# A change to a kernel

A Trainium2 kernel in raw Bass. Each change is traced through the code before it is run; then its result is given, and at the end why.

## The inputs

From the reference program:

~~~python
D_MODEL = 1024
BATCH = 1
SEQ = 1024
DEPTH = 2
DEC_BATCH = 8
DEC_SEQ = 16
PAST_LEN = 256
CHUNK = 64
N_EVEN = (DEPTH + 1) // 2
N_ODD = DEPTH // 2
EPS = 1e-6
F32 = jnp.float32
FOX_HEADS = 8
FOX_HEAD_DIM = 64
FOX_WIDTH = FOX_HEADS * FOX_HEAD_DIM
FOX_QBLOCK = 128
FOX_F_BIAS = 4.0
ML_HEADS = 4
ML_HEAD_DIM = 128
ML_WIDTH = ML_HEADS * ML_HEAD_DIM
ML_CONV = 4
ML_F_BIAS = 3.0
GLA_HEADS = 4
GLA_DK = 128
GLA_DV = 256
GLA_KW = GLA_HEADS * GLA_DK
GLA_VW = GLA_HEADS * GLA_DV
GLA_RANK = 16
GLA_TAU = 16.0
D_FF = 4 * D_MODEL
EVEN_SPLITS = (FOX_WIDTH, FOX_WIDTH, FOX_WIDTH, FOX_HEADS,
               2 * ML_WIDTH, ML_WIDTH, ML_WIDTH, ML_HEADS, ML_HEADS)
EVEN_IN = 3 * FOX_WIDTH + FOX_HEADS + 4 * ML_WIDTH + 2 * ML_HEADS
ODD_SPLITS = (GLA_KW, GLA_KW, GLA_VW, GLA_VW, GLA_RANK)
ODD_IN = 2 * GLA_KW + 2 * GLA_VW + GLA_RANK
kernel_name = "fox_mlstm_gla_streaming_step"
_drawn_inputs = setup_inputs
def setup_inputs(seed: int = 0) -> dict:
    key = jax.random.key(seed)
    ks = iter(jax.random.split(key, 32))
    def nrm(shape, scale=1.0):
        return jax.random.normal(next(ks), shape, F32) * scale
    D = D_MODEL
    return {
        "x_prompt": nrm((BATCH, SEQ, D)),
        "x_sample": nrm((DEC_BATCH, DEC_SEQ, D)),
        "cache_fox_k": nrm((N_EVEN, DEC_BATCH, PAST_LEN, FOX_HEADS, FOX_HEAD_DIM)),
        "cache_fox_v": nrm((N_EVEN, DEC_BATCH, PAST_LEN, FOX_HEADS, FOX_HEAD_DIM)),
        "cache_fox_logf": jax.nn.log_sigmoid(FOX_F_BIAS + nrm((N_EVEN, DEC_BATCH, PAST_LEN, FOX_HEADS))),
        "state_mlstm_c": nrm((N_EVEN, DEC_BATCH, ML_HEADS, ML_HEAD_DIM, ML_HEAD_DIM), 0.5),
        "state_mlstm_n": nrm((N_EVEN, DEC_BATCH, ML_HEADS, ML_HEAD_DIM), 0.5),
        "state_mlstm_m": nrm((N_EVEN, DEC_BATCH, ML_HEADS)),
        "state_mlstm_conv": nrm((N_EVEN, DEC_BATCH, ML_CONV - 1, 2 * ML_WIDTH)),
        "state_gla_s": nrm((N_ODD, DEC_BATCH, GLA_HEADS, GLA_DK, GLA_DV)),
        "norm_mix": 1.0 + nrm((DEPTH, D), 0.05),
        "norm_ffn": 1.0 + nrm((DEPTH, D), 0.05),
        "norm_final": 1.0 + nrm((D,), 0.05),
        "w_in_even": nrm((N_EVEN, D, EVEN_IN), D ** -0.5),
        "b_fox_f": FOX_F_BIAS + nrm((N_EVEN, FOX_HEADS), 0.5),
        "conv_w_ml": nrm((N_EVEN, ML_CONV, 2 * ML_WIDTH), ML_CONV ** -0.5),
        "conv_b_ml": nrm((N_EVEN, 2 * ML_WIDTH), 0.02),
        "b_ml_i": nrm((N_EVEN, ML_HEADS), 0.1),
        "b_ml_f": ML_F_BIAS + nrm((N_EVEN, ML_HEADS), 0.5),
        "g_ml": 1.0 + nrm((N_EVEN, ML_WIDTH), 0.05),
        "w_in_odd": nrm((N_ODD, D, ODD_IN), D ** -0.5),
        "w_gla_a2": nrm((N_ODD, GLA_RANK, GLA_KW), GLA_RANK ** -0.5),
        "b_gla_a": nrm((N_ODD, GLA_KW), 0.02),
        "g_gla": 1.0 + nrm((N_ODD, GLA_VW), 0.05),
        "w_out": nrm((DEPTH, D, D), D ** -0.5),
        "w_ff1": nrm((DEPTH, D, D_FF), D ** -0.5),
        "w_ff2": nrm((DEPTH, D_FF, D), D_FF ** -0.5),
    }
def setup_inputs(seed=0):
    import zlib
    import numpy as np
    out = dict(_drawn_inputs(seed))
    spreads = {}
    factors = {'cache_fox_logf': 2.783, 'b_gla_a': 5.824, 'g_gla': 3.23}
    for name, (base, spread) in spreads.items():
        noise = np.random.default_rng([zlib.crc32(name.encode()), seed]).standard_normal(out[name].shape)
        drawn = base * np.exp(spread * noise) if base else spread * noise
        out[name] = __import__('jax').numpy.asarray(drawn.astype(out[name].dtype))
    for name, factor in factors.items():
        out[name] = (out[name] * factor).astype(out[name].dtype)
    return out
~~~

## The kernel

This version passes the check below. Parts that the changes do not touch are left out, as marked.

~~~python
from contextlib import ExitStack
import numpy as np
import concourse.bass as bass
from concourse import mybir
F32 = mybir.dt.float32
F32R = mybir.dt.float32r
ALU = mybir.AluOpType
ACT = mybir.ActivationFunctionType
AX = mybir.AxisListType
P = 128
D = 1024
KC = D // P
SEQ, NSEQ, STEP, PAST = 1024, 8, 16, 256
T = SEQ + NSEQ * STEP
NT = T // P
PT = SEQ // P
GN = T // 3
FH, FD = 8, 64
MH, MD = 4, 128
GH, GK, GV = 4, 128, 256
TAPS = 4
FF = 4 * D
SLAB = 2048
COLS = 256
EPS = 1e-6
BIG = 1e30
TAU = 16.0
LEVELS = [64, 32, 16, 8, 4, 2, 1]
UNIT = 4672
# ... lines 30 to 32 left out
C_ID, C_MQ, C_MC, C_MB, C_ONE, C_MW, C_IND, C_C16 = 0, 128, 256, 384, 512, 640, 880, 888
# ... lines 34 to 43 left out
    wide = np.full((P, 240), -BIG, np.float32)
# ... lines 45 to 48 left out
    sel = np.zeros((P, 8, P), np.float32)
# ... lines 50 to 68 left out
def streaming_step(nc, i, o, scratch, park_mo, park_mv, park_gv, park_cb):
    ctx = ExitStack()
    with ctx:
        def sb(name, shape):
            return ctx.enter_context(nc.sbuf_tensor(name, shape, F32))
        def sem(name):
            return ctx.enter_context(nc.semaphore(name))
# ... lines 76 to 79 left out
        def span(start, end, of=pairs):
            q = start // (2 * UNIT)
            assert end <= (q + 1) * 2 * UNIT
            return of[q][:, start - q * 2 * UNIT:end - q * 2 * UNIT]
        raw = sb("raw", [P, 2, SLAB])
        at_split = -(-nc.sbuf_base // 32) * 32
        lend = sb("lend", [P, 4 * SLAB])
        split = nc.alloc_sbuf_tensor_at("split", [P, 2, 2, SLAB], F32R, offset=at_split)
        masks = sb("masks", [P, C_N])
        sel = sb("sel", [P, 8, P])
        spare = sb("spare", [P, 2048])
# ... lines 91 to 96 left out
        ps = ctx.enter_context(nc.psum_tensor("ps", [P, 8, 512], F32))
# ... lines 98 to 102 left out
        def unit(k, n=4608, at=0):
            return span(k * UNIT + at, k * UNIT + at + n)
        def fm(k, chunks=4):
            return unit(k, chunks * T).rearrange("p (c t) -> p c t", c=chunks)
        def tm(k, width):
            return unit(k, NT * width).rearrange("p (n w) -> p n w", n=NT)
        def mask(c, n=P):
            return masks[:, c:c + n]
        ident = mask(C_ID)
# ... lines 112 to 115 left out
        lfT = few(NT * 8).rearrange("p (n h) -> p n h", n=NT)
        ssum, rstd = few(NT), few(NT)
        eps = few(1)
        stat = few(32)
        conv_w = params[:, 0:32].rearrange("p (j c) -> p j c", j=TAPS)
        conv_b, g_ml, b_gla, g_gla = params[:, 32:40], params[:, 40:44], params[:, 44:48], params[:, 48:56]
        pe_stage, act_stage, dve_stage, pool_stage = (sem(n) for n in ("pe_stage", "act_stage", "dve_stage", "pool_stage"))
# ... lines 123 to 139 stand in the diff
        fv_in = [sem("fv_in0"), sem("fv_in1")]
# ... lines 141 to 168 stand in the diff
        def slabs_of(w, at, n):
            return [columns(w, at + COLS * c) for c in range(n)]
# ... lines 171 to 175 left out
        OUT0 = len(first_slabs)
# ... lines 177 to 205 left out
        def enter(eng, stage):
            for s in (pe_stage, act_stage, dve_stage, pool_stage):
                eng.wait_ge(s, stage)
# ... lines 209 to 213 left out
        def wide(k):
            return span(k * UNIT, k * UNIT + NT * D)
# ... lines 216 to 224 left out
        MQ, MK, FK, FQ = fm(4), fm(5), fm(6), fm(7)
        FV, MO = tm(0, 512), fm(6)
# ... lines 227 to 234 left out
        GQ, GKT, GG, GVT, CB = fm(6), fm(7), features(2), tokens(0), fm(4)
        CB_, CTMP = fm(2), fm(3)
# ... lines 237 to 514 left out
        def mlp_dve(dve, layer, x, hid):
# ... lines 516 to 535 left out
            def final_tiles(add):
                for n in range(NT + 1):
# ... lines 538 to 542 left out
                    m = n - 1
                    inverse(dve, NT * 4 + m)
                    dve.wait_ge(root_ready, NT * 4 + m + 1)
                    if m >= 4:
                        dve.wait_ge(slot_moved[m % 4], 64 + 16 * (m // 4))
                    dve.scalar_tensor_tensor(out=unit(0, D, (m % 4) * D), in0=x[:, m], scalar=rstd[:, m:m + 1],
                                             in1=norm_parts(4)[2], op0=ALU.mult, op1=ALU.mult).then_inc(y_ready, 1)
            blocks(dve, body)
        base2 = 2 * UNIT
        F_LOG, F_TMP, F_SUM = spare[32:40, 0:T], glrow[32:40, :], sel.rearrange("p h t -> p (h t)")[32:40, :]
# ... lines 553 to 556 left out
        RESET = glrow[:, :]
# ... lines 558 to 576 left out
        place = [base2]
# ... lines 578 to 593 stand in the diff
        (WT,), GB, AT, QG, KW = (take_heads(n) for n in (1, 2, 2, 2, 2))
        CN = take(MH * 129).rearrange("p (h d) -> p h d", h=MH)
# ... lines 596 to 599 left out
        NROW, NOUT, NB = take(128), take(128), take(512)
        NCOL, NNEW, NGATE = take(32), take(4), take(40)
        assert place[0] <= base2 + 2 * UNIT
        CRAW = [unit(0, 1024, 1024 * h) for h in range(2)] + [spare[:, 1024 * h:1024 * (h + 1)] for h in range(2)]
        CRAW = [row.rearrange("p (b d) -> p b d", b=NSEQ) for row in CRAW]
        QGB = [lend[:, T:T + NSEQ * 144], unit(4, NSEQ * 144, 1024)]
# ... lines 606 to 612 left out
        place[0] = 5 * UNIT
# ... lines 614 to 627 left out
        RING = []
# ... lines 629 to 648 left out
        QEB = lend[:, 3584:3584 + NSEQ * 144]
# ... lines 650 to 652 left out
        def starts(n):
            return slice(SEQ, T, STEP) if n else slice(0, SEQ, P)
# ... lines 655 to 663 left out
        def _(sp):
# ... lines 665 to 676 left out
            def tokens_in(x):
                for g in range(3):
# ... lines 679 to 681 left out
                    if g == 0:
                        sp.wait_ge(param_in, 16 * 6)
# ... lines 684 to 690 stand in the diff
                        sp.wait_ge(fkT_taken, t + 1)
# ... lines 692 to 712 stand in the diff
                    tokens_in(tokens(2))
            def mlp(layer, base):
                w1 = i["w_ff1"][layer].rearrange("(k p) (b n) -> b p k n", p=P, n=COLS)
                w2 = i["w_ff2"][layer].rearrange("(b k p) n -> b p k n", p=P, k=HC)
                with sp.Fori(0, BLOCKS) as blk:
                    for j, w in ((0, w1), (1, w1), (2, w2), (3, w2)):
                        n = base + j
                        sp.wait_ge(lo_ready, blk * 4 + (n - 1))
                        src = w[bass.ds(blk * 2 + j, 1)] if j < 2 else w[bass.ds(blk, 1), :, :, (j - 2) * 512:(j - 1) * 512]
                        src = src.rearrange("o p k n -> (o p) k n")
# ... lines 723 to 740 left out
        def _(pool):
# ... lines 742 to 770 left out
            def all_pieces_out(n):
                for r in range(3):
                    pool.wait_ge(piece_out[r], 16 * (n // 3))
            def sums_row(h):
                pool.dma_start(FNROW[head_rows(h)[1]], F_SUM[h:h + 1, :]).then_inc(rows_in[h % 2], 16)
# ... lines 776 to 782 stand in the diff
                    for c in (2 * m - 16, 2 * m - 15):
                        pool.wait_ge(fm_taken, 16 + c + 1)
                        pool.dma_start(park_mo[:, c], GATE_ST[c % 2]).then_inc(row_out[c % 2], 16)
# ... lines 786 to 820 left out
            for h in range(1, FH):
# ... lines 822 to 825 left out
                if h + 2 < FH:
                    pool.wait_ge(f_qz, h + 2)
# ... lines 828 to 853 stand in the diff
                if n >= 2:
                    pool.wait_ge(m_o, n - 1)
                pool.tensor_tensor(QG[n % 2], MQ[:, :, n * P:(n + 1) * P], GB[n % 2], ALU.mult).then_inc(m_q, 1)
            def heads_scaled(n):
# ... lines 858 to 860 left out
                pool.tensor_tensor(HST[n], NUM[n % 2][:, :, 0:128], HSC[:, n].unsqueeze(2).broadcast_to([P, MH, MD]),
                                   ALU.mult).then_inc(h_hs, 1)
            gated_queries(0)
# ... lines 864 to 876 stand in the diff
# ... lines 877 to 898 left out
# ... lines 899 to 915 stand in the diff
            leave(pool, pool_stage)
            enter(pool, S_GLA)
            pool.memset(SS.rearrange("p h v -> p (h v)"), 0.0).then_inc(l_sn, 1)
            def differences(n, levels):
                cb = CB[:, :, n * P:(n + 1) * P]
# ... lines 921 to 949 left out
            for n in range(PT):
# ... lines 951 to 953 left out
# ... lines 954 to 960 stand in the diff
# ... lines 961 to 983 left out
            for n in range(NT):
                pool.wait_ge(y_ready, n + 1)
                dst = o["y_prompt"][0, n * P:(n + 1) * P] if n < PT else o["y_sample"].rearrange("b t d -> (b t) d")
                pool.dma_start(dst, unit(0, D, (n % 4) * D)).then_inc(slot_moved[n % 4], 16)
            for r in range(4):
                pool.wait_ge(slot_moved[r], 64 + 16 * len(range(r, NT, 4)))
        @block.tensor
        def _(pe):
            pe.wait_ge(const_in, 16)
            pe.wait_ge(param_in, 16 * 6)
            pe.transpose(ps[:, 0, 0:56], unit(0, P)[0:56, :], ident[0:56, 0:56]).then_inc(par_tr, 1)
# ... lines 995 to 1092 left out
            for n in range(PT):
                for c in range(4):
                    last = pe.transpose(ps[:, n, c * P:(c + 1) * P], otok[:, n, c * P:(c + 1) * P], ident)
# ... lines 1096 to 1149 stand in the diff
                    pe.wait_ge(m_dm, n)
                if n >= 4:
# ... lines 1152 to 1173 stand in the diff
                    last = pe.transpose(ps[:, bank, h * P:(h + 1) * P], HST[n][:, h], ident)
# ... lines 1175 to 1376 left out
        def _(act):
# ... lines 1378 to 1395 left out
            def silu(j):
                act.wait_ge(conv_done, j + 1)
                one = act.activation(conv_out(j), conv_out(j), ACT.Silu)
# ... lines 1399 to 1405 stand in the diff
                act.wait_ge(fm_ready, j + 1)
# ... lines 1407 to 1487 left out
            for j, (h, q) in enumerate(fox_jobs):
# ... lines 1489 to 1495 left out
                src = ps[:, 2 * (j % 2):2 * (j % 2) + 2, :].rearrange("p b k -> p (b k)")[:, 0:w]
                act.activation(PR[j % 2][:, 0:w], src, ACT.Exp, bias=stat[:, 4 + j % 4:5 + j % 4],
                               accum_out=stat[:, 8 + j % 4:9 + j % 4]).then_inc(f_p, 1)
            for n in range(PT):
                act.wait_ge(f_ot, n + 1)
                act.activation(FQ[:, :, n * P:(n + 1) * P], ps[:, n, :].rearrange("p (c t) -> p c t", c=4), ACT.Copy)
            leave(act, act_stage)
# ... lines 1503 to 1522 stand in the diff
                    seq_keys(b + 2)
# ... lines 1524 to 1530 stand in the diff
                act.wait_ge(m_dm, n + 1)
# ... lines 1532 to 1601 left out
            for j in range(1, 5):
# ... lines 1603 to 1605 left out
                act.activation(as_groups(GQ[:, j - 1]), group(j), ACT.Copy, scale=GK ** -0.5).then_inc(fm_taken, 1)
            for m in range(4):
# ... lines 1608 to 1614 stand in the diff
                act.activation(CTMP[:, m], CTMP[:, m], ACT.Ln, bias=1.0).then_inc(a_e, 1)
                if m % 2 == 0:
                    hi_of(act, GATES1 + 4 + m // 2)
                act.wait_ge(fm_ready, 20 + j + 2)
# ... lines 1619 to 1625 stand in the diff
                    hi_of(act, GG0 + 1 + c // 2)
# ... lines 1627 to 1689 left out
        def _(dve):
            own = [0]
            def after(ins):
                link(dve, dve_own, own, ins)
# ... lines 1694 to 1800 left out
                    output(j - 1, inverted)
# ... lines 1802 to 1850 stand in the diff
                dve.tensor_tensor(WT, ps[:, 0, :].rearrange("p (h t) -> p h t", h=MH),
# ... lines 1852 to 1862 stand in the diff
                for h in range(MH):
                    last = dve.tensor_scalar(KW[n % 2][:, h], ps[:, 3, h * P:(h + 1) * P], WT[:, h, P - 1:P], None, ALU.mult)
                last.then_inc(m_kw, 1)
# ... lines 1866 to 1872 left out
            def ml_mean(n):
# ... lines 1874 to 1877 left out
                after(dve.scalar_tensor_tensor(out=DEN[:, n], in0=DEN[:, n], scalar=EPS, in1=DEN[:, n], op0=ALU.mult, op1=ALU.mult))
                dve.wait_ge(m_sq, n + 1)
# ... lines 1880 to 1886 stand in the diff
                    last = dve.scalar_tensor_tensor(out=v, in0=ps[:, bank, h * P:(h + 1) * P], scalar=g_ml[:, h:h + 1], in1=v,
# ... lines 1888 to 1907 left out
# ... lines 1908 to 1914 stand in the diff
                                QG[PT % 2][:, h].rearrange("p (b t) -> p b t", b=NSEQ)).then_inc(c_qg, 1)
# ... lines 1916 to 1953 left out
# ... lines 1954 to 1960 stand in the diff
                                         op1=ALU.min).then_inc(a_cb, 1)
                dve.wait_ge(a_e, m + 1)
# ... lines 1963 to 2008 left out
# ... lines 2009 to 2015 stand in the diff
# ... lines 2016 to 2066 left out
    scratch = nc.dram_tensor("stream", (P, NT * D), F32, kind="Internal").ap()
    park_mo = nc.dram_tensor("park_mo", (P, 4, T), F32, kind="Internal").ap()
    park_mv = nc.dram_tensor("park_mv", (T, MH * MD), F32, kind="Internal").ap()
    park_gv = nc.dram_tensor("park_gv", (T, GH * GV), F32, kind="Internal").ap()
    park_cb = nc.dram_tensor("park_cb", (P, 4, T), F32, kind="Internal").ap()
# ... lines 2072 to 2074 left out
~~~

## The check

Each version is built for the chip and then run in the instruction-level simulator with its race detector on. The run must end, and the outputs must be finite and agree with the reference within bounds. A version can fail by a data race, a semaphore race, a deadlock, NaN or inf, wrong values, a read of memory that it has not written, or a refusal by the build. The simulator fills memory that was never written with NaN and refuses most reads of bytes that still belong to an earlier tile.

## Change 1, to the kernel above

~~~diff
--- before.py
+++ after.py
@@ -123,17 +123,17 @@
         dve_own, act_own, pool_own = sem("dve_own"), sem("act_own"), sem("pool_own")
         raw_in = [sem("raw_in0"), sem("raw_in1")]
         hi_ready, lo_ready, slab_begun = sem("hi_ready"), sem("lo_ready"), sem("slab_begun")
-        const_in, sel_in, param_in, gate_in, later_in, odd_in = (
-            sem(n) for n in ("const_in", "sel_in", "param_in", "gate_in", "later_in", "odd_in"))
+        const_in, param_in, gate_in, odd_in = (
+            sem(n) for n in ("const_in", "param_in", "gate_in", "odd_in"))
         gain_in = sem("gain_in")
         out_done = sem("out_done")
-        parked = sem("parked")
         par_tr, par_ev = sem("par_tr"), sem("par_ev")
         sq_done, tr_ready, tr_taken, root_ready = (sem(n) for n in ("sq_done", "tr_ready", "tr_taken", "root_ready"))
         xs_ready, x_in = sem("xs_ready"), [sem(f"x_in{r}") for r in range(3)]
         fm_ready, fm_taken, tmj_ready, tmj_taken, gate_ready = (
             sem(n) for n in ("fm_ready", "fm_taken", "tmj_ready", "tmj_taken", "gate_ready"))
-        conv_ready, conv_done = sem("conv_ready"), sem("conv_done")
+        conv_done, zeroed = sem("conv_done"), sem("zeroed")
+        Z_CONV, Z_QB, Z_QGB, Z_RESET, Z_QEB = 1, 2, 3, 5, 6
         g_raw, g_a, g_b, g_rows, g_tr, g_cols = (sem(n) for n in ("g_raw", "g_a", "g_b", "g_rows", "g_tr", "g_cols"))
         fkT_ready, fkT_taken = sem("fkT_ready"), sem("fkT_taken")
         fk_out = sem("fk_out")
@@ -141,28 +141,28 @@
         row_out = [sem("row_out0"), sem("row_out1")]
         f_qz, f_kh, f_nh, f_s, f_mx, f_p, f_pt, f_pts, f_o, f_oev, f_ot = (
             sem(n) for n in ("f_qz", "f_kh", "f_nh", "f_s", "f_mx", "f_p", "f_pt", "f_pts", "f_o", "f_oev", "f_ot"))
-        s_kt, s_kts, s_q, s_s, s_mx, s_p, s_pn, s_pt, s_pts, s_o, s_oev = (
-            sem("s_" + n) for n in ("kt", "kts", "q", "s", "mx", "p", "pn", "pt", "pts", "o", "oev"))
+        s_kt, s_kta, s_ktd, s_q, s_r, s_rows, s_s, s_mx, s_p, s_pt, s_pts, s_o, s_oev, s_ot, s_ott = (
+            sem("s_" + n) for n in ("kt", "kta", "ktd", "q", "r", "rows", "s", "mx", "p", "pt", "pts", "o", "oev", "ot", "ott"))
+        seq_in = [sem(f"seq_in{r}") for r in range(NSEQ // 2)]
         rows_in = [sem("rows_in0"), sem("rows_in1")]
         slot_moved = [sem(f"slot_moved{r}") for r in range(4)]
-        m_b, m_gl, m_s, m_kt, m_dm, m_w, m_g, m_q, m_a, m_kw, m_o, m_num, m_sq, m_u, m_cn = (
-            sem("m_" + n) for n in ("b", "gl", "s", "kt", "dm", "w", "g", "q", "a", "kw", "o", "num", "sq", "u", "cn"))
-        c_in, c_tr, c_ev, c_qg, c_kw, c_u, c_cn, c_ct, c_zero, c_o, c_out = (
-            sem("c_" + n) for n in ("in", "tr", "ev", "qg", "kw", "u", "cn", "ct", "zero", "o", "out"))
+        m_rows, m_sk, m_dm, m_w, m_g, m_q, m_a, m_kw, m_o, m_num, m_sq, m_u, m_cn = (
+            sem("m_" + n) for n in ("rows", "sk", "dm", "w", "g", "q", "a", "kw", "o", "num", "sq", "u", "cn"))
+        c_in, c_tr, c_ev, c_qg, c_kw, c_u, c_cn, c_ct, c_o, c_out = (
+            sem("c_" + n) for n in ("in", "tr", "ev", "qg", "kw", "u", "cn", "ct", "o", "out"))
         h_mean, h_root, h_hs, h_tr, h_mix = (sem("h_" + n) for n in ("mean", "root", "hs", "tr", "mix"))
         w_y, w_add = sem("w_y"), sem("w_add")
         ff_h, ff_relu, ff_sq, ff_hi, ff_lo, ff_y, ff_add = (sem("ff_" + n) for n in ("h", "relu", "sq", "hi", "lo", "y", "add"))
         norm_hi, mix_hi, mix_lo = sem("norm_hi"), sem("mix_hi"), sem("mix_lo")
         piece_out = [sem(f"piece_out{r}") for r in range(3)]
-        back_in = sem("back_in")
+        park_moves = sem("park_moves")
         gv_back = [sem(f"gv_back{r}") for r in range(3)]
-        a_e, a_cb, a_pre, a_scan = (sem("a_" + n) for n in ("e", "cb", "pre", "scan"))
+        a_e, a_cb, a_scan = (sem("a_" + n) for n in ("e", "cb", "scan"))
         cb_back = [sem(f"cb_back{r}") for r in range(3)]
         l_d, l_e, l_m, l_ks, l_kt, l_ktev, l_eb, l_qe = (sem("l_" + n) for n in ("d", "e", "m", "ks", "kt", "ktev", "eb", "qe"))
         l_free, l_keb, l_kd, l_qeb = sem("l_free"), sem("l_keb"), sem("l_kd"), sem("l_qeb")
         l_a, l_o, l_u, l_sn, l_osc = (
             sem("l_" + n) for n in ("a", "o", "u", "sn", "osc"))
-        l_v = sem("l_v")
         y_ready = sem("y_ready")
         def columns(w, at):
             return w[:, at:at + COLS].rearrange("(k p) n -> p k n", p=P)
@@ -578,16 +578,20 @@
         def take(n):
             place[0] += n
             return span(place[0] - n, place[0])
-        KIN = [take(1024) for _ in range(2)] + [lend[:, 3 * T + 1024 * r:3 * T + 1024 * (r + 1)] for r in range(2)]
-        VIN = [take(1024) for _ in range(2)] + [lend[:, 3 * T + 1024 * r:3 * T + 1024 * (r + 1)] for r in range(2, 4)]
-        KIN, VIN = ([b.rearrange("p (j f) -> p j f", j=2) for b in ring] for ring in (KIN, VIN))
-        KT = take(1536).rearrange("p (c k) -> p c k", c=4)
-        QB = [take(640) for _ in range(2)]
-        LOG_F = [take(384).rearrange("p (j r) -> p j r", j=3) for _ in range(2)]
-        LNEW, SP, SPT_, PLF = take(128), take(384), take(384), take(128)
-        SPT = SPT_.rearrange("p (j r) -> p j r", j=3)
+        place[0] = base2 + 4096
+        SEQ_IN = [take(2048), lend[:, T:T + 2048], raw[:, 0], raw[:, 1]]
+        SP = [take(384) for _ in range(2)]
+        SPT = [take(384).rearrange("p (j r) -> p j r", j=3) for _ in range(2)]
+        R_OLD, R_NEW, UPTO = take(256), take(128), take(128)
+        STRICT, PLF = take(128), take(128).rearrange("p (j r) -> p j r", j=2)
+        HEADS = [take(128) for _ in range(2)]
         assert place[0] <= base2 + 2 * UNIT
-        LATER = spare[:, 0:1152].rearrange("p (j k) -> p j k", j=3)
+        SEQ_IN += [span(base2 + 2048 * r, base2 + 2048 * r + 2048) for r in range(2)]
+        SEQ_IN += [lend[:, 3 * T + 2048 * r:3 * T + 2048 * r + 2048] for r in range(2)]
+        KIN, VIN = ([b[:, 1024 * s:1024 * s + 1024].rearrange("p (j f) -> p j f", j=2) for b in SEQ_IN] for s in range(2))
+        KT2 = unit(0, 2 * 4 * 384).rearrange("p (r c k) -> p r c k", r=2, c=4)
+        EACH = spare[:, 0:NSEQ * P]
+        QB = unit(0, NSEQ * P, 3072).rearrange("p (c b x) -> p c b x", c=4, b=NSEQ)
         place[0] = base2
         def take_heads(n):
             return [take(512).rearrange("p (h t) -> p h t", h=MH) for _ in range(n)]
@@ -684,7 +688,35 @@
                 sp.dma_start(x[:, PT], i["x_sample"].rearrange("b t d -> (b t) d")).then_inc(x_in[2], 16)
             sp.dma_start(masks[:, :], i["c_masks"]).then_inc(const_in, 16)
             tokens_in(tokens(4))
+            def seq_load(b):
+                for buf, src in ((KIN, i["cache_fox_k"]), (VIN, i["cache_fox_v"])):
+                    sp.dma_start(buf[b], src[0, b].rearrange("(j p) h d -> p j (h d)", p=P)).then_inc(seq_in[b // 2], 16)
+            def attention_loads():
+                enter(sp, S_FOX)
+                for r in range(3):
+                    sp.wait_ge(piece_out[r], 16 * 2 * NT // 3)
+                rows = o["p_fox_v"][0, 0].rearrange("(n p) h d -> p n (h d)", p=P)
+                sp.dma_start(FV[:, 0:2], rows[:, 0:2]).then_inc(fv_in[0], 16)
+                sp.dma_start(FV[:, 2:PT], rows[:, 2:PT]).then_inc(fv_in[1], 16)
+                sp.dma_start(FV[:, PT], o["s_fox_v"][0].rearrange("b t h d -> (b t) (h d)")).then_inc(fv_in[1], 16)
+                sp.dma_start(STRICT, i["c_later"][:, 0:P]).then_inc(const_in, 16)
+                for j in range(2):
+                    sp.dma_start(PLF[:, j].rearrange("p (b h) -> p b h", b=NSEQ),
+                                 i["cache_fox_logf"][0, :, j * P:(j + 1) * P].rearrange("b p h -> p b h")).then_inc(const_in, 16)
+                sp.wait_ge(lo_ready, OUT0)
+                for b in range(4):
+                    seq_load(b)
+                enter(sp, S_FOXS)
+                for b in range(4, NSEQ):
+                    seq_load(b)
+                enter(sp, S_ML)
+                sp.dma_start(NROW[0:32, :], i["state_mlstm_n"][0].rearrange("b h d -> (b h) d")).then_inc(c_in, 16)
+                sp.dma_start(NB[0:NSEQ, :], i["state_mlstm_n"][0].rearrange("b h d -> b (h d)")).then_inc(c_in, 16)
+                for h in range(MH):
+                    sp.dma_start(CRAW[h], i["state_mlstm_c"][0, :, h].rearrange("b e d -> e b d")).then_inc(c_in, 16)
             for n, src in enumerate(first_slabs):
+                if n == OUT0:
+                    attention_loads()
                 load(n, src)
                 if n == GATES0 + 4:
                     for t in range(NT):
@@ -692,21 +724,6 @@
                         dst = o["p_fox_k"][0, 0, t * P:(t + 1) * P].rearrange("t h d -> t (h d)") if t < PT \
                             else o["s_fox_k"][0].rearrange("b t h d -> (b t) (h d)")
                         sp.dma_start(dst, FKST).then_inc(fk_out, 16)
-                if n == OUT0 + 1:
-                    for stage in (pe_stage, act_stage, dve_stage, pool_stage):
-                        sp.wait_ge(stage, S_FOX)
-                    for r in range(3):
-                        sp.wait_ge(piece_out[r], 16 * 2 * NT // 3)
-                    rows = o["p_fox_v"][0, 0].rearrange("(n p) h d -> p n (h d)", p=P)
-                    sp.dma_start(FV[:, 0:2], rows[:, 0:2]).then_inc(fv_in[0], 16)
-                    sp.dma_start(FV[:, 2:PT], rows[:, 2:PT]).then_inc(fv_in[1], 16)
-                    sp.dma_start(FV[:, PT], o["s_fox_v"][0].rearrange("b t h d -> (b t) (h d)")).then_inc(fv_in[1], 16)
-                    for stage in (pe_stage, act_stage, dve_stage, pool_stage):
-                        sp.wait_ge(stage, S_ML)
-                    sp.dma_start(NROW[0:32, :], i["state_mlstm_n"][0].rearrange("b h d -> (b h) d")).then_inc(c_in, 16)
-                    sp.dma_start(NB[0:NSEQ, :], i["state_mlstm_n"][0].rearrange("b h d -> b (h d)")).then_inc(c_in, 16)
-                    for h in range(MH):
-                        sp.dma_start(CRAW[h], i["state_mlstm_c"][0, :, h].rearrange("b e d -> e b d")).then_inc(c_in, 16)
                 if n == OUT0 + 2:
                     for stage in (pe_stage, act_stage, dve_stage, pool_stage):
                         sp.wait_ge(stage, S_OUT0)
@@ -776,7 +793,7 @@
             enter(pool, S_PROJ0)
             for r in range(3):
                 last = pool.memset(conv_in(r)[:, 0:3], 0.0)
-            last.then_inc(conv_ready, 1)
+            last.then_inc(zeroed, 1)
             for m in range(1, OUT0 - 1):
                 lo_of(pool, m + 1)
                 if m in (8, 9):
@@ -828,26 +845,16 @@
                     sums_row(h + 2)
             leave(pool, pool_stage)
             enter(pool, S_FOXS)
-            pool.memset(QB[0], 0.0)
-            pool.memset(QB[1], 0.0).then_inc(s_q, 1)
-            pool.dma_start(LATER.rearrange("p j k -> p (j k)"), i["c_later"]).then_inc(later_in, 16)
-            for jt in range(2):
-                pool.dma_start(PLF.rearrange("p (b j h) -> p b j h", b=NSEQ, j=2)[:, :, jt],
-                               i["cache_fox_logf"][0, :, jt * P:(jt + 1) * P].rearrange("b p h -> p b h")).then_inc(later_in, 16)
-            for b in range(NSEQ):
-                if b >= 4:
-                    pool.wait_ge(s_o, b - 3)
-                for buf, src in ((KIN, i["cache_fox_k"]), (VIN, i["cache_fox_v"])):
-                    pool.dma_start(buf[b % 4], src[0, b].rearrange("(j p) h d -> p j (h d)", p=P)).then_inc(slot_moved[b % 4], 16)
-            pool.dma_start(sel.rearrange("p h t -> p (h t)"), i["c_sel"]).then_inc(sel_in, 16)
+            pool.memset(QB, 0.0).then_inc(zeroed, 1)
+            pool.dma_start(sel.rearrange("p h t -> p (h t)"), i["c_sel"]).then_inc(gate_in, 16)
             all_pieces_out(4 * NT)
             pool.memset(MV[:, :, :, 128:129], 1.0)
             for n in range(NT):
                 pool.dma_start(MV[:, n, :, 0:128],
-                               park_mv[n * P:(n + 1) * P].rearrange("p (h d) -> p h d", h=MH)).then_inc(back_in, 16)
+                               park_mv[n * P:(n + 1) * P].rearrange("p (h d) -> p h d", h=MH)).then_inc(park_moves, 16)
             leave(pool, pool_stage)
             enter(pool, S_ML)
-            pool.dma_start(fm(6), park_mo).then_inc(back_in, 16)
+            pool.dma_start(fm(6), park_mo).then_inc(park_moves, 16)
             pool.memset(CN.rearrange("p h d -> p (h d)"), 0.0).then_inc(m_cn, 1)
             def gated_queries(n):
                 pool.wait_ge(m_g, n + 1)
@@ -864,13 +871,13 @@
             for n in range(PT):
                 gated_queries(n + 1)
                 if n == 0:
-                    pool.memset(QGB[0], 0.0).then_inc(c_zero, 1)
+                    pool.memset(QGB[0], 0.0).then_inc(zeroed, 1)
                 if n >= 1:
                     heads_scaled(n - 1)
             heads_scaled(PT - 1)
             leave(pool, pool_stage)
             enter(pool, S_MLS)
-            pool.memset(QGB[1], 0.0).then_inc(c_zero, 1)
+            pool.memset(QGB[1], 0.0).then_inc(zeroed, 1)
             put(o["p_mlstm_c"][0, 0].rearrange("h e d -> e h d"), CN_OUT)
             put(o["p_mlstm_n"][0, 0], NOUT[0:4, :])
             pool.wait_ge(c_o, 1)
@@ -899,17 +906,17 @@
             mlp_pool(pool, 0, MLP0)
             leave(pool, pool_stage)
             enter(pool, S_PROJ1)
-            pool.dma_start(scratch, wide(2)).then_inc(parked, 16)
+            pool.dma_start(scratch, wide(2)).then_inc(park_moves, 16)
             pool.dma_start(sel.rearrange("p h t -> p (h t)"), i["c_levels"]).then_inc(odd_in, 16)
             pool.dma_start(WA2[0:16, :], i["w_gla_a2"][0]).then_inc(odd_in, 16)
             link(pool, pool_own, pown, pool.memset(RESET, 1.0))
             pool.memset(RESET[:, starts(0)], 0.0)
-            pool.memset(RESET[:, starts(1)], 0.0).then_inc(a_pre, 1)
+            pool.memset(RESET[:, starts(1)], 0.0).then_inc(zeroed, 1)
             for m in range(ODD, GG0 + 3):
                 lo_of(pool, m + 1)
                 if m == GV0 - 1:
                     pool.wait_ge(a_scan, 4)
-                    pool.dma_start(park_cb, CB_).then_inc(parked, 16)
+                    pool.dma_start(park_cb, CB_).then_inc(park_moves, 16)
                 if m >= GV0 and m < GG0:
                     pieces_out(4 * NT + NT * (m - GV0))
             all_pieces_out(8 * NT)
@@ -954,7 +961,7 @@
                 key_differences(n + 1)
             leave(pool, pool_stage)
             enter(pool, S_GLAS)
-            pool.memset(QEB, 0.0).then_inc(l_v, 1)
+            pool.memset(QEB, 0.0).then_inc(zeroed, 1)
             state_factors(PT)
             put(o["p_gla_s"][0, 0].rearrange("h k v -> k h v"), SS)
             def state_in(h):
@@ -1096,54 +1103,78 @@
                 last.then_inc(f_ot, 1)
             leave(pe, pe_stage)
             enter(pe, S_FOXS)
-            pe.wait_ge(later_in, 48)
-            def seq_out(b):
-                pe.wait_ge(s_pn, b + 1)
-                for t in range(3):
-                    last = pe.transpose(ps[:, 4, t * P:(t + 1) * P], SP[:, t * P:(t + 1) * P], ident)
-                last.then_inc(s_pt, 1)
-                pe.wait_ge(s_pts, b + 1)
+            def seq_keys(b):
+                pe.wait_ge(seq_in[b // 2], 64)
                 if b >= 1:
-                    pe.wait_ge(s_oev, b)
-                for c in range(4):
-                    for t in range(3):
-                        v = VIN[b % 4][:, t, c * P:(c + 1) * P] if t < 2 else FV[:, PT, c * P:(c + 1) * P]
-                        last = pe.matmul(ps[:, 6, c * 32:(c + 1) * 32], v, SPT[:, t, c * 32:(c + 1) * 32],
-                                         start=(t == 0), stop=(t == 2))
-                last.then_inc(s_o, 1)
-            def seq_keys(b):
-                pe.wait_ge(slot_moved[b % 4], 32 * (b // 4 + 1))
-                if b >= 1:
-                    pe.wait_ge(s_kts, b)
+                    pe.wait_ge(s_kta, b)
+                    pe.wait_ge(s_ktd, b)
                 for j in range(2):
                     for c in range(4):
                         at = c * 256 + j * P
-                        last = pe.transpose(ps[:, at // 512, at % 512:at % 512 + P], KIN[b % 4][:, j, c * P:(c + 1) * P], ident)
+                        last = pe.transpose(ps[:, at // 512, at % 512:at % 512 + P], KIN[b][:, j, c * P:(c + 1) * P], ident)
                 last.then_inc(s_kt, 1)
+            def gate_rows():
+                pe.wait_ge(const_in, 64)
+                old, new = ps[0:64, 5, 0:256], ps[0:FH, 6, 0:P]
+                pe.matmul(old[:, 0:P], PLF[:, 0], STRICT, start=True, stop=False)
+                pe.matmul(old[:, 0:P], PLF[:, 1], mask(C_ONE), start=False, stop=True)
+                pe.matmul(old[:, P:2 * P], PLF[:, 1], STRICT, start=True, stop=True)
+                pe.wait_ge(s_q, 1)
+                pe.matmul(new, lfT[:, PT], UPTO, start=True, stop=True).then_inc(s_r, 1)
             def seq_scores(b):
-                pe.wait_ge(s_kts, b + 1)
-                pe.wait_ge(s_q, b + 2)
+                pe.wait_ge(s_kta, b + 1)
+                pe.wait_ge(s_ktd, b + 1)
+                if b == 0:
+                    pe.wait_ge(s_rows, 1)
+                    pe.wait_ge(s_q, 2)
                 if b >= 2:
                     pe.wait_ge(s_p, b - 1)
                 out = ps[:, 2 + b % 2, 0:384]
                 for c in range(4):
-                    pe.matmul(out, QB[b % 2][:, c * P:(c + 1) * P], KT[:, c, :], start=(c == 0), stop=False)
+                    pe.matmul(out[32 * c:32 * c + 32], QB[:, c, b], KT2[:, b % 2, c], start=True, stop=False)
+                pe.matmul(out[:, 0:256], EACH[0:64, P * b:P * b + P], R_OLD[0:64], start=False, stop=False)
+                pe.matmul(out[:, 256:384], EACH[0:FH, 0:P], R_NEW[0:FH], start=False, stop=False)
+                pe.matmul(out[:, 256:384], ident, mask(C_MW + 112 - STEP * b), start=False, stop=True).then_inc(s_s, 1)
+            def seq_probs(b):
+                pe.wait_ge(s_p, b + 1)
+                if b >= 1:
+                    pe.wait_ge(s_pts, b)
                 for t in range(3):
-                    pe.matmul(out, LOG_F[b % 2][:, t, :], LATER[:, t, :], start=False, stop=False)
-                pe.matmul(out[:, 256:384], ident, mask(C_MW + 112 - STEP * b), start=False, stop=True).then_inc(s_s, 1)
+                    last = pe.transpose(ps[:, 4, t * P:(t + 1) * P], SP[b % 2][:, t * P:(t + 1) * P], ident)
+                last.then_inc(s_pt, 1)
+            def seq_values(b):
+                pe.wait_ge(s_pts, b + 1)
+                if b >= 1:
+                    pe.wait_ge(s_oev, b)
+                for t in range(3):
+                    for c in range(4):
+                        v = VIN[b][:, t, c * P:(c + 1) * P] if t < 2 else FV[:, PT, c * P:(c + 1) * P]
+                        last = pe.matmul(ps[32 * c:32 * c + 32, 5, 0:P], SPT[b % 2][:, t, 32 * c:32 * c + 32], v,
+                                         start=(t == 0), stop=(t == 2))
+                last.then_inc(s_o, 1)
+            def seq_turn(b):
+                pe.wait_ge(s_oev, b + 1)
+                if b >= 1:
+                    pe.wait_ge(s_ott, b)
+                pe.transpose(ps[:, 6, 0:P], HEADS[b % 2], ident).then_inc(s_ot, 1)
             seq_keys(0)
+            gate_rows()
             seq_scores(0)
             seq_keys(1)
             for b in range(NSEQ):
                 if b + 1 < NSEQ:
                     seq_scores(b + 1)
+                seq_probs(b)
                 if b + 2 < NSEQ:
                     seq_keys(b + 2)
-                seq_out(b)
+                if b >= 1:
+                    seq_turn(b - 1)
+                seq_values(b)
+            seq_turn(NSEQ - 1)
             leave(pe, pe_stage)
             enter(pe, S_ML)
-            pe.wait_ge(sel_in, 16)
-            pe.wait_ge(back_in, 16 * NT)
+            pe.wait_ge(gate_in, 80)
+            pe.wait_ge(park_moves, 16 * NT)
             def ml_inputs(n):
                 t = slice(n * P, (n + 1) * P)
                 if n >= 1:
@@ -1152,22 +1183,22 @@
                     pe.wait_ge(h_mix, n - 3)
                 for h in range(MH):
                     last = pe.matmul(ps[:, 0, h * P:(h + 1) * P], sel[:, h, :], BM_ALL[:, t], start=True, stop=True)
-                last.then_inc(m_b, 1)
+                last.then_inc(m_rows, 1)
                 if n >= 1:
                     pe.wait_ge(m_g, n)
                 for h in range(MH):
                     last = pe.matmul(ps[:, 1, h * P:(h + 1) * P], sel[:, h, :], GL_ALL[:, t], start=True, stop=True)
-                last.then_inc(m_gl, 1)
+                last.then_inc(m_rows, 1)
                 if n >= 1:
                     pe.wait_ge(m_a, n)
                 for h in range(MH):
                     last = pe.matmul(ps[:, 2, h * P:(h + 1) * P], MK[:, h, t], MQ[:, h, t], start=True, stop=True)
-                last.then_inc(m_s, 1)
+                last.then_inc(m_sk, 1)
                 if n >= 1:
                     pe.wait_ge(m_kw, n)
                 for h in range(MH):
                     last = pe.transpose(ps[:, 3, h * P:(h + 1) * P], MK[:, h, t], ident)
-                last.then_inc(m_kt, 1)
+                last.then_inc(m_sk, 1)
             def heads_turn(n, bank):
                 pe.wait_ge(h_hs, n + 1)
                 for h in range(MH):
@@ -1399,7 +1430,7 @@
                 if j >= 4:
                     link(act, act_own, own, one)
                     act.activation(conv_out(j), conv_out(j), ACT.Copy, scale=MD ** -0.5)
-            act.wait_ge(conv_ready, 1)
+            act.wait_ge(zeroed, Z_CONV)
             for j in range(20):
                 if j % 2 == 0 and j >= 2:
                     hi_of(act, j // 2 + 1)
@@ -1503,20 +1534,28 @@
             enter(act, S_FOXS)
             def seq_keys(b):
                 act.wait_ge(s_kt, b + 1)
-                if b >= 1:
-                    act.wait_ge(s_s, b)
-                act.activation(KT[:, :, 0:256], ps[:, 0:2, :].rearrange("p b (c k) -> p (b c) k", c=2), ACT.Copy).then_inc(s_kts, 1)
+                if b >= 2:
+                    act.wait_ge(s_s, b - 1)
+                act.activation(KT2[:, b % 2, 0:2, 0:256], ps[:, 0, :].rearrange("p (c k) -> p c k", c=2), ACT.Copy).then_inc(s_kta, 1)
             def seq_exp(b):
                 act.wait_ge(s_mx, b + 1)
-                act.activation(SP, ps[:, 2 + b % 2, 0:384], ACT.Exp, bias=stat[:, 1:2], accum_out=stat[:, 2:3]).then_inc(s_p, 1)
+                if b >= 2:
+                    act.wait_ge(s_pt, b - 1)
+                act.activation(SP[b % 2], ps[:, 2 + b % 2, 0:384], ACT.Exp, bias=stat[:, 2 + b % 2:3 + b % 2],
+                               accum_out=stat[:, 4 + b % 2:5 + b % 2]).then_inc(s_p, 1)
+            def seq_probs(b):
+                act.wait_ge(s_pt, b + 1)
+                if b >= 2:
+                    act.wait_ge(s_o, b - 1)
+                act.activation(SPT[b % 2].rearrange("p j r -> p (j r)"), ps[:, 4, 0:384], ACT.Copy).then_inc(s_pts, 1)
             seq_keys(0)
+            act.wait_ge(s_r, 1)
+            act.activation(R_OLD[0:64], ps[0:64, 5, 0:256], ACT.Copy)
+            act.activation(R_NEW[0:FH], ps[0:FH, 6, 0:P], ACT.Copy, scale=-1.0).then_inc(s_rows, 1)
             seq_exp(0)
             seq_keys(1)
             for b in range(NSEQ):
-                act.wait_ge(s_pt, b + 1)
-                if b >= 1:
-                    act.wait_ge(s_o, b)
-                act.activation(SPT_, ps[:, 4, 0:384], ACT.Copy).then_inc(s_pts, 1)
+                seq_probs(b)
                 if b + 1 < NSEQ:
                     seq_exp(b + 1)
                 if b + 2 < NSEQ:
@@ -1524,7 +1563,7 @@
             leave(act, act_stage)
             enter(act, S_ML)
             def ml_weights(n):
-                act.wait_ge(m_gl, n + 1)
+                act.wait_ge(m_rows, 2 * n + 2)
                 if n >= 2:
                     act.wait_ge(m_cn, n)
                 act.activation(GB[n % 2].rearrange("p h t -> p (h t)"), ps[:, 1, :], ACT.Exp).then_inc(m_g, 1)
@@ -1608,7 +1647,7 @@
                 j = 5 + 2 * m
                 act.wait_ge(fm_ready, 20 + j + 1)
                 if m == 0:
-                    act.wait_ge(parked, 16)
+                    act.wait_ge(park_moves, 16 * NT + 32)
                 act.activation(as_groups(CB_[:, m]), group(j), ACT.Identity, bias=b_gla[:, m:m + 1]).then_inc(fm_taken, 1)
                 act.wait_ge(a_cb, m + 1)
                 link(act, act_own, own, act.activation(CTMP[:, m], CTMP[:, m], ACT.Exp))
@@ -1619,7 +1658,7 @@
                 act.activation(as_groups(GKT[:, m]), group(j + 1), ACT.Copy).then_inc(fm_taken, 1)
             for m in range(GV0, GG0):
                 hi_of(act, m + 1)
-            act.wait_ge(parked, 32)
+            act.wait_ge(park_moves, 16 * NT + 48)
             for c in range(8):
                 j = 13 + c
                 if c in (0, 2, 4):
@@ -1802,49 +1841,57 @@
             output(NJ - 1, biggest(NJ + 1, True))
             leave(dve, dve_stage)
             enter(dve, S_FOXS)
-            dve.tensor_copy(KT[:, :, 256:384], FK[:, :, SEQ:T])
-            dve.wait_ge(later_in, 48)
-            dve.wait_ge(s_q, 1)
-            plf = PLF.rearrange("p (b j h) -> p b j h", b=NSEQ, j=2)
-            after(dve.tensor_tensor(LNEW.rearrange("p (h q) -> p h q", q=STEP), lfT[:, PT].unsqueeze(2).broadcast_to([P, FH, STEP]),
-                                    mask(C_C16, 16).unsqueeze(1).broadcast_to([P, FH, STEP]), ALU.mult))
-            def seq_queries(b):
-                LP = LOG_F[b % 2]
+            def seq_keys(b):
+                dve.wait_ge(s_kt, b + 1)
                 if b >= 2:
                     dve.wait_ge(s_s, b - 1)
+                dve.tensor_copy(KT2[:, b % 2, 2:4, 0:256], ps[:, 1, :].rearrange("p (c k) -> p c k", c=2)).then_inc(s_ktd, 1)
+            def seq_max(b):
+                dve.wait_ge(s_s, b + 1)
+                if b >= 2:
+                    dve.wait_ge(s_p, b - 1)
+                after(dve.tensor_reduce(stat[:, b % 2:b % 2 + 1], ps[:, 2 + b % 2, 0:384], AX.X, ALU.max))
+                dve.tensor_scalar(stat[:, 2 + b % 2:3 + b % 2], stat[:, b % 2:b % 2 + 1], -1.0, None, ALU.mult).then_inc(s_mx, 1)
+            def seq_out(b):
+                dve.wait_ge(s_p, b + 1)
+                after(dve.reciprocal(stat[:, 6 + b % 2:7 + b % 2], stat[:, 4 + b % 2:5 + b % 2]))
+                dve.wait_ge(s_o, b + 1)
+                if b >= 2:
+                    dve.wait_ge(s_ot, b - 1)
+                dve.tensor_scalar(HEADS[b % 2], ps[:, 5, 0:P], stat[:, 6 + b % 2:7 + b % 2], None, ALU.mult).then_inc(s_oev, 1)
+            def seq_features(b):
+                dve.wait_ge(s_ot, b + 1)
                 t = slice(SEQ + b * STEP, SEQ + (b + 1) * STEP)
                 for r in range(2):
-                    dve.tensor_copy(QB[b % 2][64 * r:64 * r + 64].rearrange("p (c x) -> p c x", x=160)[:, :, r * 16:r * 16 + 16],
-                                    FQ[64 * r:64 * r + 64, :, t])
-                for jt in range(2):
-                    dve.tensor_copy(LP[:, jt].rearrange("p (h q) -> p h q", q=STEP),
-                                    plf[:, b, jt].unsqueeze(2).broadcast_to([P, FH, STEP]))
-                dve.tensor_scalar(LP[:, 2], LNEW, mask(C_IND + b, 1), None, ALU.mult).then_inc(s_q, 1)
-            def seq_max(b):
-                dve.wait_ge(s_s, b + 1)
-                after(dve.tensor_reduce(stat[:, 0:1], ps[:, 2 + b % 2, 0:384], AX.X, ALU.max))
-                dve.tensor_scalar(stat[:, 1:2], stat[:, 0:1], -1.0, None, ALU.mult).then_inc(s_mx, 1)
-            seq_queries(0)
-            seq_queries(1)
+                    last = dve.tensor_copy(FQ[64 * r:64 * r + 64, :, t],
+                                           ps[64 * r:64 * r + 64, 6, 0:P].rearrange("p (c x) -> p c x", x=32)[:, :, 16 * r:16 * r + 16])
+                last.then_inc(s_ott, 1)
+            dve.tensor_tensor(UPTO.rearrange("p (b t) -> p b t", b=NSEQ), mask(C_C16, 16).unsqueeze(1).broadcast_to([P, NSEQ, STEP]),
+                              mask(C_IND, 8).unsqueeze(2).broadcast_to([P, NSEQ, STEP]), ALU.mult).then_inc(s_q, 1)
+            seq_keys(0)
+            for r in range(2):
+                dve.tensor_copy(KT2[:, r, :, 256:384], FK[:, :, SEQ:T])
+            dve.tensor_copy(EACH[0:64].rearrange("p (x t) -> p x t", t=STEP), ident[0:64, 0:64].unsqueeze(2).broadcast_to([64, 64, STEP]))
+            dve.wait_ge(zeroed, Z_QB)
+            for r in range(2):
+                last = dve.tensor_copy(QB[64 * r:64 * r + 64, :, :, 16 * r:16 * r + 16],
+                                       FQ[64 * r:64 * r + 64, :, SEQ:T].rearrange("p c (b t) -> p c b t", b=NSEQ))
+            last.then_inc(s_q, 1)
             seq_max(0)
+            seq_keys(1)
             for b in range(NSEQ):
-                dve.wait_ge(s_p, b + 1)
-                after(dve.reciprocal(stat[:, 3:4], stat[:, 2:3]))
-                dve.tensor_scalar(SP, SP, stat[:, 3:4], None, ALU.mult).then_inc(s_pn, 1)
                 if b + 1 < NSEQ:
                     seq_max(b + 1)
                 if b + 2 < NSEQ:
-                    seq_queries(b + 2)
-                dve.wait_ge(s_o, b + 1)
-                t = slice(SEQ + b * STEP, SEQ + (b + 1) * STEP)
-                for r in range(2):
-                    last = dve.tensor_copy(FQ[64 * r:64 * r + 64, :, t],
-                                           ps[64 * r:64 * r + 64, 6, 0:128].rearrange("p (c x) -> p c x", x=32)[:, :, 16 * r:16 * r + 16])
-                last.then_inc(s_oev, 1)
+                    seq_keys(b + 2)
+                if b >= 1:
+                    seq_features(b - 1)
+                seq_out(b)
+            seq_features(NSEQ - 1)
             leave(dve, dve_stage)
             enter(dve, S_ML)
             def ml_mask(n):
-                dve.wait_ge(m_b, n + 1)
+                dve.wait_ge(m_rows, 2 * n + 1)
                 if n >= 1:
                     dve.wait_ge(m_kw, n)
                 m = C_MC if n < PT else C_MB
@@ -1852,11 +1899,11 @@
                                   mask(m).unsqueeze(1).broadcast_to([P, MH, P]), ALU.add).then_inc(m_dm, 1)
             def ml_products(n):
                 dve.wait_ge(m_w, n + 1)
-                dve.wait_ge(m_s, n + 1)
+                dve.wait_ge(m_sk, 2 * n + 1)
                 if n >= 2:
                     dve.wait_ge(m_u, n - 1)
                 dve.tensor_tensor(AT[n % 2], WT, ps[:, 2, :].rearrange("p (h t) -> p h t", h=MH), ALU.mult).then_inc(m_a, 1)
-                dve.wait_ge(m_kt, n + 1)
+                dve.wait_ge(m_sk, 2 * n + 2)
                 if n == PT:
                     dve.tensor_copy(KW[n % 2].rearrange("p h t -> p (h t)"), ps[:, 3, :]).then_inc(m_kw, 1)
                     return
@@ -1880,7 +1927,7 @@
                 dve.scalar_tensor_tensor(out=SSQ[:, n], in0=SSQ[:, n], scalar=1.0 / MD, in1=DEN[:, n], op0=ALU.mult,
                                          op1=ALU.add).then_inc(h_mean, 1)
             def ml_mix(n, bank):
-                dve.wait_ge(back_in, 16 * NT + 16)
+                dve.wait_ge(park_moves, 16 * NT + 16)
                 dve.wait_ge(h_tr, n + 1)
                 for h in range(MH):
                     v = MO[:, h, n * P:(n + 1) * P]
@@ -1908,7 +1955,7 @@
             dve.wait_ge(m_kw, PT + 1)
             dve.wait_ge(m_q, PT + 1)
             def sample_inputs(h):
-                dve.wait_ge(c_zero, min(h + 1, 2))
+                dve.wait_ge(zeroed, Z_QGB + min(h, 1))
                 if h >= 2:
                     dve.wait_ge(m_o, PT + h - 1)
                 dve.tensor_copy(QGB[h % 2].rearrange("p (b x) -> p b x", x=144)[:, :, 0:STEP],
@@ -1954,7 +2001,7 @@
             mlp_dve(dve, 0, tokens(2), HID0)
             leave(dve, dve_stage)
             enter(dve, S_PROJ1)
-            dve.wait_ge(a_pre, 1)
+            dve.wait_ge(zeroed, Z_RESET)
             for m in range(4):
                 dve.wait_ge(fm_taken, 20 + 5 + 2 * m + 1)
                 dve.scalar_tensor_tensor(out=CTMP[:, m], in0=CB_[:, m], scalar=-1.0, in1=CB_[:, m], op0=ALU.mult,
@@ -2009,7 +2056,7 @@
             gla_mix(PT - 1)
             leave(dve, dve_stage)
             enter(dve, S_GLAS)
-            dve.wait_ge(l_v, 1)
+            dve.wait_ge(zeroed, Z_QEB)
             after(dve.memset(LA, 0.0))
             for l in range(3, 8):
                 gla_choose(PT, l)
~~~

### Trace

1. The diff in order, without judgement.
- Semaphores: `sel_in`, `later_in`, `parked`, `back_in`, `conv_ready`, `c_zero`, `a_pre`, `l_v` go. `zeroed` (Z values 1, 2, 3, 5, 6), `park_moves`, `seq_in[0..3]` and new `s_*` and `m_rows`/`m_sk` come.
- Sample attention buffers: `SEQ_IN[0..7]`, `SP`, `SPT`, `R_OLD`, `R_NEW`, `UPTO`, `STRICT`, `PLF`, `HEADS`, `KT2`, `EACH`, `QB`.
- SP: cache loads move here from the Pool queue, into `attention_loads`, run before `load(OUT0)`.
- Pool: K/V loads and their `slot_moved[b % 4]` increments are removed; the memsets signal `zeroed`.
- PE, ACT, DVE: sample attention rewritten over banks 0 to 6.
- mLSTM, GLA: waits renamed to the merged semaphores.

2. Does each `zeroed` threshold name its own memset? Pool order is conv 1, `QB` 2, `QGB[0]` 3, `QGB[1]` 4, `RESET` 5, `QEB` 6. `Z_QGB + min(h, 1)` gives 3 for h=0 and 4 later. All match.

3. Other merged counts. `m_rows` rises twice per n: 2n+1 is the mask product and 2n+2 the GL product. `m_sk` does the same for scores and transposes. `park_moves` is 144 after MV, 160 after MO, 176 after scratch, 192 after `park_cb`; the waits `16 * NT`, +16, +32, +48 agree. `const_in` gets masks 16, STRICT 16, two PLF 32: 64. `gate_in` 80 depends on earlier increments in lines left out.

4. Space and aliasing. From base2+4096: SEQ_IN[0] ends at 6144, SP 6912, SPT 7680, rows and UPTO 8192, STRICT 8320, PLF 8448, HEADS 8704, under 9344. The lend slots cover 1152 to 3200 and 3456 to 7552 of 8192. `KT2` takes unit 0 columns 0 to 3071 and `QB` 3072 to 4095; `FV[:, PT]` starts at 4096 and survives. The fox buffers live while SP fills lend, base2+4096 and STRICT/PLF are in lines left out.

5. Can raw be overwritten while a slab is needed? `sp.wait_ge(lo_ready, OUT0)` precedes the loads. In `mlp`, slab n waits for n-1, meaning slabs 0 to n-2 are split, so OUT0 means slab OUT0-1 is split. `load(OUT0)` follows `enter(sp, S_ML)`, after PE has read `KIN[2]` and `KIN[3]`. Closed.

6. Score operands. `QB[:, c, b]` is [128, 32] and writes partitions 32c to 32c+31, 384 columns; each start clears a different quadrant of one bank. The row is 16·head + t. `EACH[p, 16x+t] = ident[p, x]`, so columns 128b onward select rows 8b to 8b+7, the (b, h) rows of `R_OLD`. `R_OLD` is the sum of later past logs: PLF0·STRICT + PLF1·ones, then PLF1·STRICT. `R_NEW` is minus the running sum of new logs. The dropped term depends only on the query row, so softmax cancels it.

7. Do `gate_rows` starts destroy anything? In bank 5 the third matmul's start clears bits after the first group is finished; the Trainium skill's PSUM page says data stays. ACT reads bank 5 before `s_pts` 1, which gates `seq_values(0)`.

8. Ring hazards. b=0: keys, scores, max, exp, probs, values proceed. b=1: scores(2) needs `s_kta` 3, which ACT gives after exp(1), which needs `s_mx` 2 from DVE iteration 0. Turn(0) needs `s_oev` 1, posted after `s_o` 1. b=7: turn(6), values(7), turn(7). SP[b%2] waits `s_pt` b-1, SPT waits `s_o` b-1, HEADS waits `s_ot` b-1, KT2 waits `s_s` b-1, bank 5 waits `s_oev` b. `stat[4 + b%2]` is guarded because `s_mx` b+1 follows DVE's seq_out(b-2). No cycle appears.

9. Values: bank 5 has four open groups, one per quadrant, with t outside c; quadrants are independent. The transpose of HEADS gives [feature, 32c+16r+t], and partitions 64r with columns 16r are copied to FQ. Layout holds. `seq_in[b // 2]` gets 2 sequences × 2 DMAs × 16 = 64, the value waited for.

10. What did the removed Pool block carry besides data? It posted `.then_inc(slot_moved[b % 4], 16)` for K and V, so with 8 sequences each `slot_moved[r]` got 2 × 2 × 16 = 64. The new loads post to `seq_in`. Who still depends on `slot_moved`? Unchanged code in `final_tiles`: `if m >= 4: dve.wait_ge(slot_moved[m % 4], 64 + 16 * (m // 4))`. Pool ends with `pool.wait_ge(slot_moved[r], 64 + 16 * len(range(r, NT, 4)))`.

11. Could an unprinted increment supply that 64? In the passing version, m=4 must wait for output tile 0: 64 from caches plus 16 is exactly 80. A further 64 elsewhere would have let DVE overwrite slot 0 before its output DMA landed, and would contradict the threshold. The base of 64 is precisely the removed traffic.

12. Final phase by hand after the change. DVE writes tiles m=0 to 3 and `y_ready` reaches 4. Pool issues outputs 0 to 3, so each `slot_moved` reaches 16. At m=4 DVE waits for `slot_moved[0] >= 80`; it holds 16. Pool's n=4 waits for `y_ready >= 5`, which only that blocked DVE instruction can post. Neither advances. Even were DVE past, Pool's closing wait for r=0 wants 64+48=112 against 48 available.

13. The rewritten attention traces clean on the printed lines; the remaining uncertainty there is lifetime of the fox buffers that SP's early loads may touch. The lost 64 counts of `slot_moved` stop every schedule at output tile 4. The forecast is a hang in the final normalisation, between DVE and Pool.

Verdict before the run: it deadlocks (chance of passing: 3 in 100).

### Result

The version deadlocked.

~~~text
DeadlockException: Deadlock detected!
simulate(): machine quiescent with 17 timeline(s) still parked — deadlock:
  Core 0: DVE waits for PL, PL waits for DVE.
  The program has branches, so an instruction said to be still to come may never run.
  Core 0: DVE is stuck at I-18086 (TensorScalarPtr, ke
~~~

## Trying a fix

Steps 10 to 12 found this. The message, cut at its end, has DVE and PL waiting for each other; its stuck `TensorScalarPtr` at I-18086 is likely the `scalar_tensor_tensor` of `final_tiles`. Both `slot_moved` thresholds must drop the 64 that moved to `seq_in`.

~~~diff
--- before.py
+++ after.py
@@ -545,5 +545,5 @@
                     dve.wait_ge(root_ready, NT * 4 + m + 1)
                     if m >= 4:
-                        dve.wait_ge(slot_moved[m % 4], 64 + 16 * (m // 4))
+                        dve.wait_ge(slot_moved[m % 4], 16 * (m // 4))
                     dve.scalar_tensor_tensor(out=unit(0, D, (m % 4) * D), in0=x[:, m], scalar=rstd[:, m:m + 1],
                                              in1=norm_parts(4)[2], op0=ALU.mult, op1=ALU.mult).then_inc(y_ready, 1)
@@ -994,5 +994,5 @@
                 pool.dma_start(dst, unit(0, D, (n % 4) * D)).then_inc(slot_moved[n % 4], 16)
             for r in range(4):
-                pool.wait_ge(slot_moved[r], 64 + 16 * len(range(r, NT, 4)))
+                pool.wait_ge(slot_moved[r], 16 * len(range(r, NT, 4)))
         @block.tensor
         def _(pe):
~~~

At m=4 the wait becomes 16, which output tile 0 alone supplies; at m=8 it is 32. The closing waits become 48 for r=0 and 32 for the others, equal to the outputs counted. Each slot still has one output in flight. The remaining risk is a fault in the rewritten attention that the hang hid, such as a buffer lifetime in left-out lines or wrong values, but the run likely got past that stage. A pass is expected. Chance of passing: 89 in 100.

The patched version passed the check.

The pass confirms that the two waits were the fault; on a chip the patched version was not run. It cures: DVE's 16 and 32 still hold tiles 4 and 8 until the slot's earlier output has landed, and nothing of the change is given up. Neither hunk was tested alone.

## Why change 1 failed

The deciding rule comes from the code: a threshold must be reachable from the increments that remain. Before the change, the Pool queue's cache loads supplied the base of both waits, so the constant counted traffic from a much earlier phase. A chip would hang too: the Trainium skill's page on debugging hangs lists unsatisfiable semaphore waits as a cause.

The trace in hindsight. The forecast of a hang was right. Step 10 decided it, by listing what the removed Pool loop posted besides data, and step 12 carried the counts through the final phase.

Parts of the trace rested on left-out lines: the earlier increments behind `gate_in` 80 in step 3, the lifetime of the fox buffers in step 4, the body of `load` in step 5, and the contents of `c_later` and the masks in step 6. Step 11 inferred from the threshold that no unprinted increment supplies the 64, and the deadlock bears that out. The patched version differs only in the two waits and passed, so the other doubts raised no fault in the simulator.

To carry over. When a change takes increments off a semaphore, total the counts they used to add, and find every remaining wait on it whose threshold counts any of them, even in a far phase that the diff leaves alone.
